# A change to a kernel

A Trainium2 kernel in Tile. Each change is traced through the code before it is run; then its result is given, and at the end why.

## The inputs

From the reference program:

~~~python
D_MODEL = 1024
BATCH = 1
SEQ = 256
DEPTH = 2
HEAD_DIM = 64
ATTN_HEADS = 8
ATTN_WIDTH = ATTN_HEADS * HEAD_DIM
GLA_HEADS = 4
GLA_DK = 64
GLA_DV = 128
GLA_K_WIDTH = GLA_HEADS * GLA_DK
GLA_V_WIDTH = GLA_HEADS * GLA_DV
GLA_GATE_RANK = 16
GLA_TAU = 16.0
GLA_CHUNK = 64
MIX_WIDTH = ATTN_WIDTH + GLA_V_WIDTH
IN_WIDTH = 3 * ATTN_WIDTH + 2 * GLA_K_WIDTH + 2 * GLA_V_WIDTH + GLA_GATE_RANK
D_FF = -(-8 * D_MODEL // (3 * 256)) * 256
ROPE_THETA = 500000.0
ROPE_DIM = HEAD_DIM // 4
DILATED_PATTERNS = ((128, 1), (512, 4), (2048, 16))
N_PATTERNS = len(DILATED_PATTERNS)
N_KEYS = DILATED_PATTERNS[0][0] // DILATED_PATTERNS[0][1] + 1
Q_BLOCK = 128
RMS_EPS = 1e-6
F32 = jnp.float32
DEPTH_2 = 1
N_HEADS_FOX = 8
N_HEADS_MOBA = 8
FOX_WIDTH = N_HEADS_FOX * HEAD_DIM
MOBA_WIDTH = N_HEADS_MOBA * HEAD_DIM
MIX_WIDTH_2 = FOX_WIDTH + MOBA_WIDTH
IN_WIDTH_2 = 3 * FOX_WIDTH + 3 * MOBA_WIDTH + N_HEADS_FOX
MOBA_BLOCK = 256
MOBA_TOPK = 3
MOBA_Q_CHUNK = 64
TOP_K = 4
def setup_inputs(seed=0):
    out = dict(first_inputs(seed))
    for name, value in second_inputs(seed + 1).items():
        if name != "x":
            out[name + "_2"] = value
    return out
def setup_inputs(seed=0):
    import zlib
    import numpy as np
    out = dict(_drawn_inputs(seed))
    spreads = {}
    factors = {'b_ada_2': 4.525,
     'g_pre_mix_2': 6.004,
     'g_post_mix_2': 5.861,
     'b_forget_2': 8.0,
     'rel_bias_2': 3.91,
     'g_pre_ffn_2': 2.726,
     'g_post_ffn_2': 8.0,
     'b_router_2': 6.478,
     'b_gate_up_2': 8.0,
     'b_down_2': 52.876}
    for name, (base, spread) in spreads.items():
        noise = np.random.default_rng([zlib.crc32(name.encode()), seed]).standard_normal(out[name].shape)
        drawn = base * np.exp(spread * noise) if base else spread * noise
        out[name] = jnp.asarray(drawn.astype(out[name].dtype))
    for name, factor in factors.items():
        out[name] = (out[name] * factor).astype(out[name].dtype)
    return out
~~~

## The kernel

This version passes the check below. Parts that the changes do not touch are left out, as marked.

~~~python
import math
from contextlib import ExitStack, contextmanager
import numpy as np
import concourse.bass as bass
import concourse.tile as tile
from concourse import mybir
F32 = mybir.dt.float32
BF16 = mybir.dt.bfloat16
F32R = mybir.dt.float32r
I32 = mybir.dt.int32
U32 = mybir.dt.uint32
AF = mybir.ActivationFunctionType
ALU = mybir.AluOpType
AX = mybir.AxisListType
PSUM = bass.MemoryType.PSUM
DRAM = bass.MemoryType.DRAM
P = 128
T = 256
D = 1024
KC = D // P
DFF = 2816
NF = DFF // P
NE = 32
NEG = -1e30
# ... lines 25 to 30 stand in the diff
NREG = 4
C_ROPE = 0
C_DIL = C_ROPE + 32
C_CAU = C_DIL + T
NCST = C_CAU + T
C_IOTA = P
def constants():
    c = np.zeros((P, NCST), np.float32)
    p = np.arange(P)
    half = 8
    inv = (np.float32(500000.0) ** (-(np.arange(half, dtype=np.float32) * np.float32(2.0)) / np.float32(16))).astype(np.float32)
    for t in range(2):
        ang = (p + P * t).astype(np.float32)[:, None] * inv[None, :]
        c[:, C_ROPE + 16 * t: C_ROPE + 16 * t + 8] = np.cos(ang)
        c[:, C_ROPE + 16 * t + 8: C_ROPE + 16 * t + 16] = np.sin(ang)
    dist = P + p[:, None] - np.arange(T)[None, :]
    mult = ((dist >= 0) & (dist <= 128)).astype(np.int64)
    mult += (dist >= 0) & (dist % 4 == 0)
    mult += (dist >= 0) & (dist % 16 == 0)
    c[:, C_DIL:C_DIL + T] = np.where(mult > 0, np.log(np.maximum(mult, 1)), NEG)
    c[:, C_CAU:C_CAU + T] = np.where(dist >= 0, 0.0, NEG)
    u = p[:, None]
    t = p[None, :]
    msk = np.zeros((P, P + 7 * 64), np.float32)
    msk[p, p] = 1
    lev = np.zeros((P, 9 * P), np.float32)
    lev[:, :P] = u > t
    lev[:, 8 * P:] = u <= t
    for i, n in enumerate(LEVELS):
        base = t // n * n
        mid = base + n // 2
        right = (t >= mid) & (u >= mid) & (u <= t)
        left = (t < mid) & (u > t) & (u < mid)
        lev[:, (1 + i) * P:(2 + i) * P] = right | left
        same = (u // n) == (t // n)
        right = (t % n >= n // 2)[0]
        msk[:, P + i * 64:P + (i + 1) * 64] = (same & (u % n < n // 2))[:, right]
    idio = np.zeros((P, 2 * P), np.float32)
    idio[p, p] = 1.0
    idio[:, C_IOTA:] = np.arange(1, P + 1)[None, :]
    d = np.arange(T)
    f = np.maximum(d, 1).astype(np.float32)
    large = 16 + (np.log(f / np.float32(16)) / np.float32(math.log(128 / 16)) * np.float32(16)).astype(np.int32)
    bucket = np.where(d < 16, d, np.minimum(large, 31))
    oh = np.zeros((P, 384), np.float32)
# ... lines 76 to 81 left out
def kernel_body(ctx, tc, I, out, stop=None, dbg=None):
    nc = tc.nc
    V, S, G, TE = nc.vector, nc.scalar, nc.gpsimd, nc.tensor
    cpool = ctx.enter_context(tc.tile_pool(name="cpool", bufs=1))
    xpool = ctx.enter_context(tc.tile_pool(name="xpool", bufs=1))
# ... lines 87 to 89 left out
    psum = dense.enter_context(tc.tile_pool(name="psum", bufs=8, space=PSUM, reuse_waits="tile"))
    dram = ctx.enter_context(tc.tile_pool(name="dram", bufs=1, space=DRAM))
    uid = [0]
    order = {}
    def nm(s):
        uid[0] += 1
        return f"{s}_{uid[0]}"
    def ps():
        return psum.tile([P, 512], F32, tag="ps", name=nm("ps"))
# ... lines 99 to 106 left out
    ident = idio[:, :P]
    mhalf = cpool.tile([P, 4], F32, name="mhalf")
    G.memset(mhalf, -0.5)
# ... lines 110 to 116 left out
    lastd = dram.tile([1, D], F32, name="lastd")
    homed = dram.tile([2, P, D], F32, name="homed")
    cumd = dram.tile([8, T], F32, name="cumd")
    def rstd_from(ss, width):
# ... lines 121 to 123 left out
        G.tensor_tensor(out=r[:, :n], in0=r[:, :n], in1=mhalf[:, :n], op=ALU.pow)
        return r
    def square_sum(src, dst, scale=1.0):
        S.activation(jpool.tile([P, 512], BF16, tag="junk", name=nm("junk"))[:, :src.shape[1]], src, AF.Square, scale=scale, accum_out=dst)
    def rstd_row(halves, junk=None):
        ss, r = small(2, "ss"), small(4, "rstd")
        for i, a in enumerate(halves):
            if junk is None:
                square_sum(a, ss[:, i:i + 1], 1.0 / 32.0)
            else:
                S.activation(junk(), a, AF.Square, scale=1.0 / 32.0, accum_out=ss[:, i:i + 1])
        G.tensor_scalar(out=r[:, :1], in0=ss[:, 0:1], scalar1=ss[:, 1:2], scalar2=EPS, op0=ALU.add, op1=ALU.add)
        G.tensor_tensor(out=r[:, :1], in0=r[:, :1], in1=mhalf[:, :1], op=ALU.pow)
        return r
    def gain(row, queue=nc.scalar):
        g = npool.tile([P, D], F32, tag="gain", name=nm("gain"), bufs=3)
        queue.dma_start(g, row.partition_broadcast(P))
        return g
    def halves(a):
        return [a[:, i * 512:(i + 1) * 512] for i in range(2)]
    def normed(t, gn, dst=None, shift=None):
        xn = dst if dst is not None else npool.tile([P, D], F32, tag="xn", name=nm("xn"), bufs=3)
        if shift is not None:
            for a, b, g in zip(halves(xn), halves(h[:, t, :]), halves(gn)):
                V.tensor_tensor(out=a, in0=b, in1=g, op=ALU.mult)
        if gn is first_gain:
# ... lines 150 to 152 left out
        else:
            r = rstd_row(halves(h[:, t, :]))
        for i, a in enumerate(halves(xn)):
            if shift is not None:
                V.scalar_tensor_tensor(a, a, r[:, 0:1], halves(shift)[i], ALU.mult, ALU.add)
            else:
                order[V] = V.scalar_tensor_tensor(a, halves(h[:, t, :])[i], r[:, 0:1], halves(gn)[i], ALU.mult, ALU.mult)
        return xn
    class Split:
# ... lines 162 to 167 left out
        def fill(self, src, groups, tok):
            for i, g in enumerate(groups):
                q = ps()
                for j in range(4):
                    TE.transpose(q[:, j * P:(j + 1) * P], src[:, (4 * i + j) * P:(4 * i + j + 1) * P], ident)
                qv = q.rearrange("p (a b) -> p a b", a=4)
                hv = self.hi[g][:, :, tok]
                order[S] = S.copy(hv, qv)
                order[V] = V.tensor_tensor(out=self.lo[g][:, :, tok], in0=qv, in1=hv.bitcast(F32), op=ALU.subtract)
    def two(a):
        return [a[:, 0:4, :], a[:, 4:8, :]]
    def toks(t):
        return slice(t * P, (t + 1) * P)
    def post_norm(t, banks, gp):
        r = rstd_row(banks)
        mg = npool.tile([P, D], F32, tag="xn", name=nm("mg"), bufs=3)
        for a, b, g in zip(halves(mg), banks, halves(gp)):
            V.tensor_tensor(out=a, in0=b, in1=g, op=ALU.mult)
        for a, b in zip(halves(h[:, t, :]), halves(mg)):
            V.scalar_tensor_tensor(a, b, r[:, 0:1], a, ALU.mult, ALU.add)
    class Piece:
        def __init__(self, raw, store=None):
            self.raw, self.store, self.w = raw, store, None
        def split(self):
            if self.w is None:
                if self.store is not None:
# ... lines 194 to 205 left out
    def mm3(o, ah, al, bh, bl, first, last):
        TE.matmul(o, lhsT=ah, rhs=bh, start=first, stop=False)
        TE.matmul(o, lhsT=al, rhs=bh, start=False, stop=False)
        order[TE] = TE.matmul(o, lhsT=ah, rhs=bl, start=False, stop=last)
# ... lines 210 to 225 left out
    def mm_tok(o, x, piece, k0, nk, ks, t):
        wh, wl = piece.split()
        for k in range(2):
            kc = k0 + k
            sl = slice(k * 512, (k + 1) * 512)
            mm3(o, x.h(kc, toks(t)), x.l(kc, toks(t)), wh[:, sl], wl[:, sl], kc == ks[0], kc == ks[1])
# ... lines 232 to 236 left out
    def side(todo, n=1):
        for _ in range(n):
            if todo:
                todo.pop(0)()
    def gemm_tok(w, c0, x, todo):
        o = [ps(), ps()]
        for i, p in enumerate(load_tok(w, c0, 0) + load_tok(w, c0, 4)):
# ... lines 244 to 247 left out
    class First:
# ... lines 249 to 254 left out
        def ready(self):
            if self.pieces is None:
# ... lines 257 to 261 left out
        def queued(self):
            with ExitStack() as st:
                for ins in self.after:
                    st.enter_context(tc.issue_after(ins))
                yield
        def run(self, x, stores, late, done):
            for p, st in zip(self.pieces[1], stores):
# ... lines 269 to 274 left out
            for t in range(2):
                o = [ps(), ps()]
                for b, pieces in zip(o, self.pieces):
                    for i, p in enumerate(pieces):
                        mm_tok(b, x, p, 2 * i, KC, (0, KC - 1), t)
                    if then is not None:
# ... lines 281 to 286 left out
    def gemm_feat(w, c0, x, evac, todo):
        for i in range(2):
            for j, p in enumerate(load_feat(w, c0 + 256 * i)):
# ... lines 290 to 293 left out
    class Out:
# ... lines 295 to 297 left out
        def load(self, g):
            return [(half, 4 * g + 2 * i, p) for half in range(2) for i, p in enumerate(load_tok(self.w, half * 512, 4 * g))]
        def front(self, x, todo):
            self.banks = [[ps(), ps()] for _ in range(2)]
# ... lines 302 to 306 left out
        def rear(self, x, t, ready=None):
            for i, (half, k0, p) in enumerate(self.back):
                mm_tok(self.banks[t][half], x, p, k0, KC, (0, KC - 1), t)
                if i == 1 and ready is not None:
                    ready()
    def attention(qT, k, v1, bias, dst):
        sa, sb, sc = [], [], []
        for u in range(4):
# ... lines 315 to 317 left out
            def scores(t=t, h0=h0, nk=nk, st=st):
                s = st["s"] = mix.tile([P, 4, T], F32, tag="s", name=nm("s"), bufs=2)
                qs = [ps()[:, :2 * nk].rearrange("p (a k) -> p a k", a=2) for _ in range(2)]
                for i in range(2):
                    for a, q in enumerate(qs):
                        rows, blk = slice(64 * a, 64 * a + 64), h0 // 2 + i
                        TE.matmul(q[:, i, :], lhsT=qT[rows, blk, toks(t)], rhs=k[rows, blk, :nk], start=True, stop=True)
                for a, q in enumerate(qs):
# ... lines 326 to 332 left out
            def transposes(t=t, st=st):
                s = st["s"]
                pT = st["pT"] = mix.tile([P, 2, 4, P], F32, tag="pT", name=nm("pT"), bufs=2)
                for kt in range(t + 1):
                    q = ps()
                    for j in range(4):
                        TE.transpose(q[:, j * P:(j + 1) * P], s[:, j, kt * P:(kt + 1) * P], ident)
                    (V.tensor_copy if kt else S.copy)(pT[:, kt].rearrange("p a b -> p (a b)"), q)
            def values(t=t, h0=h0, st=st):
                o = ps()
                ov = o[:, :4 * 65].rearrange("p (a d) -> p a d", a=4)
                for j in range(4):
                    for kt in range(t + 1):
                        TE.matmul(ov[:, j, :], lhsT=st["pT"][:, kt, j, :], rhs=v1[:, kt, h0 + j, :], start=kt == 0, stop=kt == t)
                rec = small(4, "rec")
                V.reciprocal(rec, ov[:, :, 64])
                V.tensor_tensor(out=dst[:, t, h0 * 64:(h0 + 4) * 64].rearrange("p (a d) -> p a d", a=4), in0=ov[:, :, :64],
                                in1=rec.unsqueeze(2).to_broadcast([P, 4, 64]), op=ALU.mult)
# ... lines 351 to 354 left out
    def qk_transpose(src, t, dst, scale=None):
        q = ps()
        for b in range(4):
            TE.transpose(q[:, b * P:(b + 1) * P], src[:, b * P:(b + 1) * P], ident)
        qv = q.rearrange("p (b k) -> p b k", b=4)
        if scale is None:
            S.copy(dst[:, :, toks(t)], qv)
        else:
            S.activation(dst[:, :, toks(t)], qv, AF.Copy, scale=scale)
    def rope(src, t):
# ... lines 365 to 369 left out
        V.tensor_tensor(out=a, in0=v, in1=cs[:, 0:8].unsqueeze(1).unsqueeze(1).to_broadcast(ab), op=ALU.mult)
        V.tensor_tensor(out=b, in0=v, in1=cs[:, 8:16].unsqueeze(1).unsqueeze(1).to_broadcast(ab), op=ALU.mult)
        V.tensor_tensor(out=v[:, :, 0, :], in0=a[:, :, 0, :], in1=b[:, :, 1, :], op=ALU.subtract)
        V.tensor_tensor(out=v[:, :, 1, :], in0=a[:, :, 1, :], in1=b[:, :, 0, :], op=ALU.add)
    def log_sigmoid(dst, z, shape, post):
        e = mix.tile(shape, F32, tag="pT", name=nm("lse"), bufs=2)
        V.scalar_tensor_tensor(e, z, -1.0, z, ALU.mult, ALU.min)
        S.activation(e, e, AF.Exp)
        S.activation(e, e, AF.Ln, bias=1.0)
# ... lines 379 to 381 left out
    def ada_step():
# ... lines 383 to 399 left out
        if half:
            q = ps()
            for j in range(4):
                TE.matmul(q[:, 4 * j:4 * j + 4], lhsT=m[:, j * P:(j + 1) * P], rhs=mhalf, start=True, stop=True)
            V.tensor_scalar_mul(col[:, 4 * i:4 * i + 4], q[:, 0:16].rearrange("p (a b) -> p a b", b=4)[:, :, 0], -2.0)
            if i == 5:
                q = ps()
                TE.transpose(q[0:24, :P], col, ident)
                V.tensor_tensor(out=row, in0=row, in1=q[0:24, :P], op=ALU.add)
                nc.scalar.dma_start(modd.rearrange("a (b f) -> (a b) f", f=P)[4 * g - 20:4 * g + 4], row)
    def mod_row(part, tag="xn", bufs=3):
        g = npool.tile([P, D], F32, tag=tag, name=nm("mod"), bufs=bufs)
        nc.scalar.dma_start(g, modd[part].partition_broadcast(P))
        return g
    def mixer1(lay, x, start, late, done, ready, gains):
        w = I["w_in"][lay]
        todo = []
        def tile_(shape, tag, bufs=1, dtype=F32):
            return mix.tile(shape, dtype, tag=tag, name=nm(tag), bufs=bufs)
        def f32r(tag, bufs=1, n=1024):
# ... lines 420 to 433 left out
        todo.append(start.run(x, [lambda: (f32r("big", 4), f32r("big", 4))] * 2 + [lambda: (f32r("pT", 2), f32r("pT", 2)), lambda: (f32r("A"), f32r("sr"))], late, first))
# ... lines 435 to 440 left out
        def bias(t, heads):
            b = cst[:, C_DIL + (P if t == 0 else 0):C_DIL + T]
            return b.unsqueeze(1).to_broadcast([P, 2, (t + 1) * P])
# ... lines 444 to 459 left out
        def gates():
            z = tile_([P, 512], "pT", 2)
            q = ps()
            for t in range(2):
                TE.matmul(q[:, t * T:(t + 1) * T], lhsT=lowT[:, toks(t)], rhs=wg, start=True, stop=True)
# ... lines 465 to 473 left out
        def evac_gqk(b, o):
            if b < 2:
                for a in range(2):
                    rows = slice(64 * a, 64 * a + 64)
                    S.activation(qbd[rows, b, :, a, :], o[rows].rearrange("p (t k) -> p t k", t=2), AF.Copy, scale=0.125)
# ... lines 479 to 481 left out
        E = [[tile_([P, 8 * P], "big", 4) for _ in range(2)] for _ in range(2)]
        def decays(pr, t):
            for half in range(2):
                q = ps()
                c0 = t * P + half * 512
                TE.matmul(q, lhsT=gh[:, t, toks(pr)], rhs=wlev[:, c0:c0 + 512], start=True, stop=False)
                TE.matmul(q, lhsT=gl[:, t, toks(pr)], rhs=wlev[:, c0:c0 + 512], start=False, stop=True)
# ... lines 489 to 497 left out
        def level(pr, t, i):
            Av = A[:, t, 2 * pr:2 * pr + 2, :]
            qs, ks = qbd[:, pr, t], kT[:, pr, toks(t)]
            if i < 0:
                q = ps()[:, :T]
                TE.matmul(q, lhsT=ks, rhs=qs, start=True, stop=True)
                V.copy_predicated(Av, msk[:, :P].unsqueeze(1).to_broadcast([P, 2, P]), q.rearrange("p (a k) -> p a k", a=2))
# ... lines 505 to 512 left out
            G.tensor_tensor(out=qt, in0=right(qs), in1=right(e.unsqueeze(1)).to_broadcast(half), op=ALU.mult)
# ... lines 514 to 517 left out
            V.copy_predicated(right(Av), ms.unsqueeze(1).to_broadcast(half), q.rearrange("p (a b n) -> p a b n", a=2, n=n // 2))
        def cross(pr, t):
            if t == 0:
                kx[pr] = tile_([P, P], "kx", 2)
                V.tensor_tensor(out=kx[pr], in0=kT[:, pr, toks(0)], in1=E[pr][0][:, 0:P], op=ALU.mult)
            else:
                qx = tile_([P, 2, P], "qx", 1)
                e = E[pr][1][:, 7 * P:8 * P]
                G.tensor_tensor(out=qx, in0=qbd[:, pr, 1], in1=e.unsqueeze(1).to_broadcast([P, 2, P]), op=ALU.mult)
# ... lines 527 to 540 left out
        def att_fill(t):
# ... lines 542 to 545 left out
            m.fill(att[:, t, :], (0,), toks(t))
# ... lines 547 to 559 left out
        def gla_out(t):
            q = ps()
            ov = q.rearrange("p (a d) -> p a d", a=4)
            for hd in range(4):
                if t == 1:
                    TE.matmul(ov[:, hd, :], lhsT=X[:, hd, :], rhs=gv[:, 0, toks(hd)], start=True, stop=False)
                TE.matmul(ov[:, hd, :], lhsT=A[:, t, hd, :], rhs=gv[:, t, toks(hd)], start=t == 0, stop=True)
# ... lines 567 to 570 left out
            for hd in range(4):
                V.scalar_tensor_tensor(go[t][:, toks(hd)], ov[:, hd, :], r[:, hd:hd + 1], sr[:, t, toks(hd)], ALU.mult, ALU.mult)
        def gla_fill(t):
            if t == 0:
                for part in (m.hi, m.lo):
                    part.append(tile_([P, 4, T], "pT", 2, F32R))
            m.fill(go[t], (1,), toks(t))
# ... lines 578 to 588 left out
    def ffn1(lay, x, start, late, done, ready):
        ah = ffn.tile([P, NF, T], F32R, tag="ah", name=nm("ah"))
        al = ffn.tile([P, NF, T], F32R, tag="al", name=nm("al"))
        def store():
            return [ffn.tile([P, 1024], F32R, tag="store", name=nm("store"), bufs=8) for _ in range(2)]
        def sg_tile():
            return ffn.tile([P, 512], F32, tag="sg", name=nm("sg"), bufs=2)
        def first(t, g, u):
# ... lines 597 to 599 left out
            return lambda: Split([ah[:, 0:4, :]], [al[:, 0:4, :]]).fill(a, (0,), toks(t))
        then = start.run(x, [store] * 4, late, first)
        for b in range(2, NF // 2):
            ws = [load_feat(I[name][lay], b * 256) for name in ("w_gate", "w_up")]
            for j in range(2):
                q = ps()
                for which in range(2):
                    mm_feat(q[:, which * T:(which + 1) * T], x, ws[which][j])
# ... lines 608 to 617 left out
        def mm_down(f, p, t, last=None):
            if last is None:
                last = f == NF - 1
            wh, wl = p.split()
            for half in range(2):
                sl = slice(half * 512, (half + 1) * 512)
                mm3(res[t][half], ah[:, f, toks(t)], al[:, f, toks(t)], wh[:, sl], wl[:, sl], f == 0, last)
# ... lines 625 to 639 left out
        order = list(range(NF - 4, NF)) + list(range(NF - 8, NF - 4))
        for f in order:
            mm_down(f, pieces[f], 1, f == order[-1])
            if f == order[5]:
# ... lines 644 to 647 left out
    with ExitStack() as cx:
# ... lines 649 to 665 left out
        def early():
# ... lines 667 to 678 left out
            nc.gpsimd.dma_start(toep.rearrange("p a m -> a p m"), rv.unsqueeze(1).to_broadcast([8, P, 384]))
            S.activation(cond, cond, AF.Silu)
        def finish(gpost, gpre, shift, nxt):
            def done(t, banks):
                post_norm(t, banks, gpost())
                xn = normed(t, gpre(), shift=shift() if shift else None)
                return lambda: nxt.fill(xn, (0, 1), toks(t))
# ... lines 686 to 688 left out
        with tc.issue_after(order[V].ins):
            starts[0].pieces[0][0].split()
        x.fill(xn0, (0, 1), toks(0))
        starts[0].after = [order[S].ins, order[V].ins]
# ... lines 693 to 696 left out
        late = lambda: x.fill(xn1, (0, 1), toks(1))
        for lay in range(2):
# ... lines 699 to 707 left out
            with tc.tile_pool(name="mix", bufs=1, side="right", reuse_waits="tile") as mix:
# ... lines 709 to 724 left out
            with tc.tile_pool(name="ffn", bufs=1, side="right", reuse_waits="tile") as ffn:
# ... lines 726 to 729 left out
        def mixer2(x, start, late, done):
# ... lines 731 to 738 left out
            k_a, k_b = [tile_([P, 4, T], "k", 2) for _ in range(2)]
            v1_a, v1_b = [tile_([P, 2, 8, 65], "v1", 2) for _ in range(2)]
            keep = [f32r("s", 2), f32r("s", 2), f32r("pT", 2), f32r("pT", 2)]
            mb = tile_([P, 8, T], "mb")
            fT, one, cum = [tile_([8, T], tag) for tag in ("fT", "one", "cum")]
            qT_a, qT_b = [tile_([P, 4, T], "qT", 2) for _ in range(2)]
# ... lines 745 to 761 left out
            def forget():
# ... lines 763 to 766 left out
                nc.scalar.dma_start(fb1, cumd.partition_broadcast(P))
                G.tensor_tensor(out=fb0, in0=fb1[:, :, :P], in1=cst[:, C_CAU + P:C_CAU + T].unsqueeze(1).to_broadcast([P, 8, P]), op=ALU.add)
                G.tensor_tensor(out=fb1, in0=fb1, in1=cst[:, C_CAU:C_CAU + T].unsqueeze(1).to_broadcast([P, 8, T]), op=ALU.add)
# ... lines 770 to 775 left out
            def evac_q(qT):
                return lambda b, o: S.activation(qT[:, b, :], o, AF.Copy, scale=0.125)
# ... lines 778 to 790 left out
            for t in range(2):
                m.fill(att[0][:, t, :], (0,), toks(t))
# ... lines 793 to 795 left out
            todo += [lambda: (bc[0](), bb[2](), ba[3]()), lambda: (bc[2](), bb[1]()), lambda: (bc[1](), bb[3]()), lambda: (bc[3](), m.fill(att[1][:, 0, :], (1,), toks(0)))]
# ... lines 797 to 799 left out
            def rear():
# ... lines 801 to 803 left out
                m.fill(att[1][:, 1, :], (1,), toks(1))
# ... lines 805 to 815 left out
                with tc.issue_after(order["mg"].ins):
                    slots(0)
                    spread(0, (0,))
                with tc.issue_after(order[V].ins):
# ... lines 820 to 823 left out
                with tc.issue_after(order[TE].ins):
# ... lines 825 to 829 left out
                with tc.issue_after(order[V].ins):
# ... lines 831 to 835 left out
        def late_mix(late=late):
# ... lines 837 to 847 left out
            nc.scalar.dma_start(lastd.rearrange("o (p c) -> (o p) c", c=8), gf[:, 0:8])
            rc = g["router"]
            nc.scalar.dma_start(rc[:, :KC * NE].rearrange("p (k e) -> p k e", k=KC), I["w_router"].rearrange("(k p) e -> p k e", p=P))
            nc.scalar.dma_start(rc[:, KC * NE:KC * NE + NE], I["b_router"][0].partition_broadcast(P))
# ... lines 852 to 854 left out
        def shifted_bias():
            rc, q = g["router"], ps()
            for kc in range(KC):
                TE.matmul(q[:, :NE], lhsT=g["gf"][:, 16 + kc:17 + kc].to_broadcast([P, P]), rhs=rc[:, kc * NE:(kc + 1) * NE], start=kc == 0, stop=kc == KC - 1)
            b = rc[:, KC * NE:KC * NE + NE]
            V.tensor_tensor(out=b, in0=b, in1=q[:, :NE], op=ALU.add)
        def done(t, banks):
# ... lines 862 to 865 left out
            ht, xt = halves(h[:, t, :]), halves(xm[:, t, :])
            for a, b, c in zip(halves(mg), banks, halves(g["post"])):
                order["mg"] = V.tensor_tensor(out=a, in0=b, in1=c, op=ALU.mult)
            def rest():
                for i, a in enumerate(halves(mg)):
                    V.scalar_tensor_tensor(ht[i], a, r[:, 0:1], ht[i], ALU.mult, ALU.add)
                    V.tensor_tensor(out=xt[i], in0=ht[i], in1=halves(g["pre"])[i], op=ALU.mult)
                g.setdefault("r", []).append(rstd_row(ht))
            return rest
        def columns(t):
            for c in range(0, KC, 4):
                q = ps()
                for j in range(4):
                    TE.transpose(q[:, j * P:(j + 1) * P], xm[:, t, (c + j) * P:(c + j + 1) * P], ident)
                S.copy(xf[:, c:c + 4, toks(t)], q.rearrange("p (a b) -> p a b", a=4))
        def rows(t):
            for a, b in zip(halves(xm[:, t, :]), halves(g["shift"])):
                V.scalar_tensor_tensor(a, a, g["r"][t][:, 0:1], b, ALU.mult, ALU.add)
        iot = idio[:, C_IOTA:C_IOTA + NE]
        def logits(t):
            if t == 0:
                rw = g["rw"] = npool.tile([P, 512], F32, tag="xn", name="rw", bufs=3)
                G.memset(rw[:, :P], 1.0)
                g["xt"] = [ps() for _ in range(2)]
                g["lg"] = []
            q = ps()
            for kc in range(KC):
                order[TE] = TE.matmul(q[:, :NE], lhsT=xf[:, kc, t * P:(t + 1) * P], rhs=g["router"][:, kc * NE:(kc + 1) * NE], start=kc == 0, stop=kc == KC - 1)
# ... lines 894 to 918 left out
        def onehot(dst, slot0, pm, g=None):
            order[V] = V.tensor_scalar(out=dst, in0=idio[:, C_IOTA + slot0:C_IOTA + slot0 + dst.shape[1]], scalar1=pm, scalar2=g, op0=ALU.is_equal,
                            op1=ALU.bypass if g is None else ALU.mult)
        def spread(e, ts=(0, 1)):
            for j in range(2):
                for t in ts:
# ... lines 925 to 927 left out
        def first_up(ts=(0, 1), kcs=range(KC)):
            for kc in kcs:
                for t in ts:
# ... lines 931 to 948 left out
        with tc.tile_pool(name="mix", bufs=1, side="right", reuse_waits="tile") as mix:
# ... lines 950 to 960 left out
        class Expert:
            def __init__(self, up, down, split=False, queue=nc.sync):
                self.up, self.down, self.ws, self.wd, self.split, self.queue = up, down, [], [], split, queue
            def load(self, n):
                for _ in range(n):
                    r = etile()
                    if len(self.ws) < KC:
                        order["load"] = self.queue.dma_start(r, self.up(len(self.ws)))
                        self.ws.append(r)
                    else:
                        k = len(self.wd)
# ... lines 972 to 976 left out
                        self.wd.append(r)
            def rest(self):
                self.load(KC + KC // 2 - len(self.ws) - len(self.wd))
        def expert(e):
            return Expert(lambda kc: I["w_gate_up"][e, kc * P:(kc + 1) * P, :], lambda b: I["w_down_2"][e, b * 256:(b + 1) * 256, :], e == NE - 1)
        first = expert(0)
        first.load(EARLY)
        rear()
        if stop == "mix2":
            return dump(h)
    with ExitStack() as cx:
        mo = cx.enter_context(tc.tile_pool(name="mo", bufs=2, reuse_waits="tile"))
        for t in range(2):
            nc.scalar.dma_start(homed[t], h[:, t, :])
        bb = mo.tile([P, 2, 512], F32R, name="bb", bufs=1)
        now = mo.tile([P, 9, NE], F32, name="now", bufs=1)
        qe = mo.tile([P, 2, NE], F32, name="qe", bufs=1)
        xmh = mo.tile([P, 2, D], F32R, name="xmh", bufs=1)
        xml = xpool.tile([P, 2, D], F32R, tag="xl", name="xml")
        mo2 = cx.enter_context(tc.tile_pool(name="mo2", bufs=2, reuse_waits="tile"))
        V.tensor_tensor(out=qe.rearrange("p a e -> p (a e)"), in0=ident[:, :64], in1=ident[:, 64:], op=ALU.add)
        ring3 = cx.enter_context(tc.tile_pool(name="ring3", bufs=1, reuse_waits="tile"))
        def g1(banks, xt, ws, kcs):
            for kc in kcs:
                for b in range(2):
                    for a in range(2):
                        c0 = b * D + a * 512
                        order[TE] = TE.matmul(banks[b][64 * a:64 * a + 64, :], lhsT=xt[:, kc, :], rhs=ws[kc][:, c0:c0 + 512], start=kc == 0, stop=kc == KC - 1)
        ARMS = [mybir.EngineType.PE, mybir.EngineType.Activation, mybir.EngineType.DVE]
        def load_bias():
            ball = mo.tile([P, 2, 512], F32, tag="yh", name="ball", bufs=1)
            with tc.issue_after(held):
                for i in range(2):
                    nc.sync.dma_start(ball[64 * i:64 * i + 64], I["b_gate_up"].rearrange("(b r) f -> r b f", b=2))
            S.copy(bb, ball)
            V.tensor_sub(bb[64:], ball[64:], bb[64:].bitcast(F32))
        def bias(banks, e):
            pick = mo.tile([P, 2, 64], F32R, tag="pick", name=nm("pick"), bufs=1)
            order[G] = G.tensor_copy(pick, qe[:, :, e:e + 1].to_broadcast([P, 2, 64]))
            for b in range(2):
                TE.matmul(banks[b], lhsT=pick.rearrange("p a n -> p (a n)"), rhs=bb[:, b, :], start=False, stop=False)
        def act(a, banks, gs=None):
            gl, ln = banks
            V.tensor_scalar(out=a, in0=gl, scalar1=7.0, scalar2=None, op0=ALU.min)
            order[S] = S.activation(gl, a, AF.Sigmoid, scale=1.702)
            V.tensor_scalar(out=ln, in0=ln, scalar1=7.0, scalar2=-7.0, op0=ALU.min, op1=ALU.max)
            if gs is None:
                V.tensor_tensor(out=a, in0=a, in1=gl, op=ALU.mult)
            else:
                V.scalar_tensor_tensor(a, a, gs, gl, ALU.mult, ALU.mult)
            order[V] = V.scalar_tensor_tensor(a, ln, 1.0, a, ALU.add, ALU.mult)
        def g2(a, wd, y, j):
            q = ps()
            av = a.rearrange("p (b n k) -> p b k n", b=2, k=2)
            for i in range(4):
                TE.transpose(q[:, i * P:(i + 1) * P], av[:, i // 2, i % 2, :], ident)
            aT = mo2.tile([P, 4, P], F32, tag="aT", name=nm("aT"), bufs=1)
            S.copy(aT.rearrange("p a b -> p (a b)"), q)
            qs = [ps(), ps()]
            at = [slice(64 * (b ^ j), 64 * (b ^ j) + 64) for b in range(2)]
            for f in range(KC):
                for b, q in enumerate(qs):
                    c0 = (f % 2) * D + b * 512
                    TE.matmul(q[at[b], :], lhsT=aT[:, f % 4, 64 * (f // 4):64 * (f // 4) + 64], rhs=wd[f // 2][:, c0:c0 + 512], start=f == 0, stop=f == KC - 1)
            for b, q in enumerate(qs):
                S.copy(y[0][at[b], b, :], q[at[b], :])
                V.tensor_tensor(out=y[1][at[b], b, :], in0=q[at[b], :], in1=y[0][at[b], b, :].bitcast(F32), op=ALU.subtract)
        def places():
            pT = mo2.tile([P, 2, T], F32R, tag="pT", name=nm("pT"), bufs=2)
            q = ps()
            for t in range(2):
                TE.transpose(q[:, t * P:(t + 1) * P], posf[:, t, :P], ident)
            S.copy(pT[:, 0, :], q[:, :T])
            S.copy(pT[0:64, 1, :], q[64:128, :T])
            V.tensor_copy(pT[64:128, 1, :], q[0:64, :T])
            return pT
        def slot_gates(e):
            q = ps()
            for t in range(2):
                TE.matmul(q[:, 0:2], lhsT=posf[:, t, :P], rhs=gate[:, t, e:e + 2], start=t == 0, stop=t == 1)
            gs = mo2.tile([P, 2], F32, tag="gs", name=nm("gs"), bufs=2)
            for j in range(2):
                for i, copy in enumerate((S.copy, V.tensor_copy)):
                    copy(gs[64 * i:64 * i + 64, j:j + 1], q[64 * j:64 * j + 64, j:j + 1])
            return gs
        def turned(pT, pg):
            n = pg.shape[2]
            q = ps()
            for t in range(2):
                TE.transpose(q[0:n, t * P:(t + 1) * P], pg[:, t, :], ident)
            S.copy(pT[0:n, :], q[0:n, :T])
        def sums(q, pT, y, t, b, first):
            for i in range(2):
                TE.matmul(q, lhsT=pT[:, b, toks(t)], rhs=y[i][:, b, :], start=first and i == 0, stop=i == 1)
        def combine(pT, y):
            for t in range(2):
                for b, a in enumerate(halves(acc[:, t, :])):
# ... lines 1074 to 1081 stand in the diff
                    TE.matmul(q, lhsT=ident, rhs=a, start=True, stop=False)
        def extra_xt(slot0, pm):
            op = mo.tile([P, 2, 32], F32R, tag="opos", name=nm("opos"), bufs=1)
            for t in range(2):
                onehot(op[:, t, :], slot0, pm(t))
            xt = mo2.tile([P, KC, 32], F32, tag="aT", name=nm("oxt"), bufs=1)
            q = ps()
            for kc in range(KC):
                for t in range(2):
                    for i, part in enumerate((xmh, xml)):
                        TE.matmul(q[:, 32 * kc:32 * kc + 32], lhsT=part[:, t, kc * P:(kc + 1) * P], rhs=op[:, t, :], start=t + i == 0, stop=t + i == 2)
            S.copy(xt.rearrange("p k n -> p (k n)"), q[:, :KC * 32])
            return xt
        def extra_in(a, xt, sel, ws):
            banks = [ps()[:, :256] for _ in range(2)]
            for b in range(2):
                for i in range(4):
                    TE.matmul(banks[b][32 * i:32 * i + 32, :], lhsT=sel(i // 2).to_broadcast([P, 32]),
                              rhs=bb[:, b, 256 * (i % 2):256 * (i % 2) + 256].bitcast(F32), start=True, stop=False)
            for kc in range(KC):
                for b in range(2):
                    for i in range(4):
                        c0 = b * D + 256 * i
                        TE.matmul(banks[b][32 * i:32 * i + 32, :], lhsT=xt[:, kc, :], rhs=ws[kc][:, c0:c0 + 256], start=False, stop=kc == KC - 1)
            act(a, banks)
        def combine4(pT, y):
            for t in range(2):
                for i in range(4):
                    q, r, a = ps()[:, :256], slice(32 * i, 32 * i + 32), acc[:, t, 256 * i:256 * i + 256]
                    TE.matmul(q, lhsT=pT[r, toks(t)], rhs=y[r, :], start=True, stop=True)
                    V.tensor_tensor(out=a, in0=a, in1=q, op=ALU.add)
        def copies4(v):
            return v.unsqueeze(1).to_broadcast([P, 4, 32])
        def extra_out(a, slot0, pm, gt, wd, pg=None):
            if pg is None:
                pg = mo2.tile([P, 512], F32, tag="g", name=nm("opg"), bufs=1)[:, :256]
            pg = pg.rearrange("p (a b) -> p a b", a=2)
            for t in range(2):
                V.tensor_scalar(out=pg[:, t, :].rearrange("p (a b) -> p a b", a=4), in0=copies4(idio[:, C_IOTA + slot0:C_IOTA + slot0 + 32]),
                                scalar1=pm(t), scalar2=gt(t), op0=ALU.is_equal, op1=ALU.mult)
            q = ps()
            for j in range(2):
                TE.transpose(q[:, j * P:(j + 1) * P], a.rearrange("p (n k) -> p k n", k=2)[:, j, :], ident)
            aT = mo2.tile([P, 4, P], F32, tag="aT", name=nm("oaT"), bufs=1)
            aT, oy = aT[:, :2, :], aT[:, 2:, :].rearrange("p a b -> p (a b)")
            S.copy(aT.rearrange("p a b -> p (a b)"), q[:, :256])
# ... lines 1128 to 1130 left out
            for f in range(KC):
                for i in range(4):
                    c0 = (f % 2) * D + 256 * i
                    TE.matmul(q[32 * i:32 * i + 32, :], lhsT=aT[:, f % 2, 32 * (f // 2):32 * (f // 2) + 32], rhs=wd[f // 2][:, c0:c0 + 256], start=f == 0, stop=f == KC - 1)
            S.copy(oy, q)
            combine4(oT, oy)
        def pick_up(banks=None):
            n, c = (2, 192) if banks is None else (4, P)
            if banks is None:
                banks = [ps() for _ in range(4)]
                for kc in range(KC):
                    for t in range(2):
                        for i, part in enumerate((xmh, xml)):
# ... lines 1144 to 1146 left out
            for i, q in enumerate(banks):
                (V.tensor_copy if i % 2 else S.copy)(x[:, n * i:n * i + n, :c], q[:, :n * c].rearrange("p (a b) -> p a b", a=n))
            return x
        def begin(e, w):
            banks = [psum.tile([P, 512], F32, tag="g1", name=nm("g1")) for _ in range(2)]
            xe = xt[:, :, 64 * (e % 2):64 * (e % 2) + 64]
            g1(banks, xe, w.ws, range(AHEAD))
            if e:
                bias(banks, e)
            return w, banks, xe, xt[:, :, P + 32 * (e % 2):P + 32 * (e % 2) + 32]
        def many(spare):
            most = nc.values_load(cmax[0:1, 0:1], min_val=0, max_val=2 * T)
            with tc.If(most > 96):
# ... lines 1160 to 1169 left out
                a1, pg = spare[:, :256], spare[:, 256:]
                with tc.For_i(0, NE, 1) as ei:
                    one = spool.tile([1, 1], I32, tag="ne", name="one", bufs=2)
                    V.tensor_copy(one, now[0:1, 6, 0:1])
                    with tc.If(nc.values_load(one[0:1, 0:1], min_val=0, max_val=2 * T) > 96):
                        w = Expert(lambda kc: I["w_gate_up"][bass.ds(ei, 1), kc * P:(kc + 1) * P, :].rearrange("o p f -> (o p) f"),
                                   lambda b: I["w_down_2"][bass.ds(ei, 1), b * 256:(b + 1) * 256, :].rearrange("o p f -> (o p) f"))
                        w.rest()
                        for c in range(6):
                            pm = lambda t: now[:, 7 * (c // 4) + t, 0:1]
                            extra_in(a1, extra_xt(32 * (c % 4), pm), lambda q: now[:, 4 + q, 0:1], w.ws)
                            extra_out(a1, 32 * (c % 4), pm, lambda t: now[:, 2 + t, 0:1], w.wd, pg)
                    for i in range(0, 9, 3):
                        then = mo2.tile([P, T], F32, tag="oT", name="then", bufs=1)[:, :3 * NE].rearrange("p (a e) -> p a e", a=3)
                        V.tensor_copy(then[:, :, :NE - 1], now[:, i:i + 3, 1:])
                        V.tensor_copy(now[:, i:i + 3, :NE - 1], then[:, :, :NE - 1])
                carry(fin)
                end()
        def counts(e):
            return nc.values_load_multi_w_load_instructions(cnt[0:1, e:e + NREG], engines=ARMS, min_val=0, max_val=T,
                                                            skip_runtime_bounds_check_because="they are compared with constants and nothing else")[1]
        xt = pick_up(g["xt"])
        dense.close()
        psum = ctx.enter_context(tc.tile_pool(name="psum2", bufs=4, space=PSUM))
        first.rest()
        nxt = begin(0, first)
        with tc.issue_after(order[TE].ins):
            ahead = places(), slot_gates(0)
            ns = counts(0)
        y = last = None
        for e in range(NE):
            j = e % 2
            w, banks, xe, xs = nxt
            if e % NREG == 0 and e:
                ns = later
            n = ns[e % NREG]
            if j == 0:
                pT, gs = ahead
            if j and e + 1 < NE:
                spread(e + 1)
            if e == 0:
                nw = expert(1)
                nw.load(len(RING2) - KC - KC // 2)
                held = order["load"].ins
# ... lines 1214 to 1220 stand in the diff
                nw.rest()
            a = mo2.tile([P, 512], F32, tag="g", name=nm("g"), bufs=1)
            act(a, banks, gs[:, j:j + 1])
            if e == 0:
                with tc.issue_after(order[S].ins), tc.issue_after(order[V].ins):
                    for t in range(2):
                        S.copy(xmh[:, t, :], xm[:, t, :])
                        V.tensor_sub(xml[:, t, :], xm[:, t, :], xmh[:, t, :].bitcast(F32))
                acc = xpool.tile([P, 2, D], F32, tag="xh", name="acc")
                G.memset(acc, 0.0)
            more = mo2.tile([P, 256], F32, tag="og", name=nm("og"), bufs=1)
            pm, gt = (lambda t: posm[:, t, e:e + 1]), (lambda t: gate[:, t, e:e + 1])
            sel = lambda q: qe[:, q, e:e + 1]
            if e:
                with tc.If(n > 64):
                    extra_in(more, xs if e > 1 else extra_xt(64, pm), sel, w.ws)
# ... lines 1237 to 1243 stand in the diff
                cmax = spool.tile([1, 1], I32, tag="ne", name="cmax", bufs=2)
                V.scalar_tensor_tensor(cmax, cnt[0:1, 0:1], 32.0, cnt[0:1, NE:NE + 1], ALU.add, ALU.max)
            with tc.issue_after(through):
                if e % NREG == NREG // 2 and e + NREG // 2 < NE:
                    later = counts(e + NREG // 2)
                if j and e + 1 < NE:
                    xt = pick_up()
                    ahead = places(), slot_gates(e + 1)
                if j == 0:
                    if last is not None:
                        combine(*last)
                    if e == NE // 2:
                        g4, bd = [mo.tile([P, 2, 512], F32, tag=tag, name=nm(tag), bufs=1) for tag in ("yh", "yl")]
                        g4, bd = g4[:, :, :P], bd[:, 0, :256]
                        gT = mo2.tile([P, T], F32, tag="oT", name="gT", bufs=1)
                        nc.scalar.dma_start(bd, I["b_down"])
                        for t in range(2):
                            G.tensor_copy(g4[:, t, :].rearrange("p (a b) -> p a b", a=4), copies4(gate[:, t, :]))
                        turned(gT, g4)
# ... lines 1263 to 1270 stand in the diff
                    extra_out(more, 64, pm, gt, w.wd)
                    if e + 1 == NE:
                        carry(fin, True)
            if e + 1 < NE:
                nxt = begin(e + 1, nw)
            if j:
                last = pT, y
        place = turn[0]
        def end():
# ... lines 1280 to 1288 stand in the diff
            for t in range(2):
                for a, b, o in zip(halves(res[:, t, :]), halves(home[:, t, :]), halves(out[t * P:(t + 1) * P, :])):
                    V.scalar_tensor_tensor(a, a, r[t][:, 0:1], b, ALU.mult, ALU.add)
                    nc.sync.dma_start(o, a)
        end()
        many(spare)
def quarters(b):
    return b.reshape(b.shape[0], 4, -1).transpose(1, 0, 2).reshape(4 * b.shape[0], -1)
def layout(inputs):
    a = {k: np.ascontiguousarray(v) for k, v in inputs.items()}
    return {
        "x": a["x"][0], **constants(), "c": a["c_2"][0].reshape(KC, P).T,
        "gmix": np.concatenate([a["attn_out_norm"], a["gla_out_norm"]], 1), "mix_pre_norm": a["mix_pre_norm"], "ffn_pre_norm": a["ffn_pre_norm"],
        "g_pre_mix": a["g_pre_mix_2"], "g_pre_ffn": a["g_pre_ffn_2"],
        "mix_post_norm": a["mix_post_norm"], "ffn_post_norm": a["ffn_post_norm"], "w_in": a["w_in"],
        "gla_w_gate_up": a["gla_w_gate_up"], "gla_b_gate": a["gla_b_gate"], "w_out": a["w_out"], "w_gate": a["w_gate"],
        "w_up": a["w_up"], "w_down": a["w_down"], "w_ada": a["w_ada_2"][0], "b_ada": a["b_ada_2"], "g_post_mix": a["g_post_mix_2"],
        "w_in_2": a["w_in_2"][0], "b_forget": a["b_forget_2"], "rel_bias": a["rel_bias_2"], "w_out_2": a["w_out_2"][0],
        "g_post_ffn": a["g_post_ffn_2"], "w_router": a["w_router_2"][0], "b_router": a["b_router_2"],
        "w_gate_up": a["w_gate_up_2"][0], "b_gate_up": quarters(a["b_gate_up_2"][0]), "w_down_2": a["w_down_2"][0], "b_down": quarters(a["b_down_2"][0]),
    }
_OUTS = [((T, D), "float32")]
def kernel(**inputs):
    import concourse.bacc as _bacc
    from concourse.bass_utils import run_bass_kernel_spmd as _run
    nc = _bacc.Bacc("TRN2", target_bir_lowering=False, num_devices=1)
    arrays, aps = {}, {}
    for name, a in layout(inputs).items():
        a = np.ascontiguousarray(a)
        arrays[f"in_{name}_dram"] = a
        aps[name] = nc.dram_tensor(f"in_{name}_dram", a.shape, mybir.dt.from_np(a.dtype), kind="ExternalInput").ap()
    out = nc.dram_tensor("out_0_dram", (T, D), F32, kind="ExternalOutput").ap()
    with tile.TileContext(nc) as tc:
        with ExitStack() as ctx:
            kernel_body(ctx, tc, aps, out)
    r = _run(nc, [arrays], core_ids=[0])
    return r.results[0]["out_0_dram"].reshape(1, T, D)
~~~

## The check

Each version is built for the chip and then run in the instruction-level simulator with its race detector on. The run must end, and the outputs must be finite and agree with the reference within bounds. A version can fail by a data race, a semaphore race, a deadlock, NaN or inf, wrong values, a read of memory that it has not written, or a refusal by the build. The simulator fills memory that was never written with NaN and refuses most reads of bytes that still belong to an earlier tile. Tile gives a tile its slot at its first write; tiles of one tag take their slots in the order in which the code first writes them, while other ready work may be reordered; a deadlock over slots is found when the kernel is built.

## Change 1, to the kernel above

~~~diff
--- before.py
+++ after.py
@@ -25,6 +25,7 @@
 EPS = 1e-6
 LEVELS = (128, 64, 32, 16, 8, 4, 2)
 AHEAD = 2
+MIDWAY = 5
 HOME = 99
 RING2 = (-1, 0, 1, -1, 2, 3, 4, 5, 6, 7, -1, -1, 8, 9, 10, 11, 12, HOME)
 EARLY = 10
@@ -1074,8 +1075,8 @@
                     q = ps()
                     sums(q, pT, y, t, b, True)
                     V.tensor_tensor(out=a, in0=a, in1=q, op=ALU.add)
-        def carry(banks, again=False):
-            for t in range(2):
+        def carry(banks, again=False, ts=(0, 1)):
+            for t in ts:
                 for a, q in zip(halves(acc[:, t, :]), banks[t]):
                     if again:
                         TE.matmul(q, lhsT=ident, rhs=a, start=False, stop=True)
@@ -1214,7 +1215,14 @@
                 load_bias()
                 g1(banks, xe, w.ws, range(AHEAD, KC - 1))
                 bias(banks, 0)
-            g1(banks, xe, w.ws, range(KC - 1 if e == 0 else AHEAD, KC))
+            if e + 1 == NE:
+                g1(banks, xe, w.ws, range(AHEAD, MIDWAY))
+                fin = [[psum.tile([P, 512], F32, tag=tag, name=nm("fin")) for _ in range(2)] for tag in ("g1", "ps")]
+                with tc.issue_after(order[TE].ins):
+                    carry(fin, ts=(0,))
+                    g1(banks, xe, w.ws, range(MIDWAY, KC))
+            else:
+                g1(banks, xe, w.ws, range(KC - 1 if e == 0 else AHEAD, KC))
             through = order[TE].ins
             if e + 1 < NE:
                 nw = expert(e + 1) if e else nw
@@ -1237,7 +1245,12 @@
             if e + 1 == NE:
                 gp2 = mo.tile([P, KC * 192], F32, tag="xt", name="gp2", bufs=1)
                 gp2, spare = gp2[:, :D], gp2[:, D:D + 512]
-                nc.scalar.dma_start(gp2, lastd[0].partition_broadcast(P))
+                nc.scalar.dma_start(gp2[0:1, :], lastd)
+                with tc.issue_after(through):
+                    for a in halves(gp2):
+                        q = ps()
+                        TE.matmul(q, lhsT=mhalf[0:1, 0:1].to_broadcast([1, P]), rhs=a[0:1, :], start=True, stop=True)
+                        S.activation(a, q, AF.Copy, scale=-2.0)
                 home = etile().rearrange("p (t d) -> p t d", t=2)
                 for t in range(2):
                     nc.sync.dma_start(home[:, t, :], homed[t])
@@ -1263,8 +1276,7 @@
                         combine4(gT, bd)
                     y = [mo.tile([P, 2, 512], F32R, tag=tag, name=nm(tag), bufs=1) for tag in ("yh", "yl")]
                 if e + 1 == NE:
-                    fin = [[psum.tile([P, 512], F32, tag="g1", name=nm("fin")) for _ in range(2)] for _ in range(2)]
-                    carry(fin)
+                    carry(fin, ts=(1,))
             g2(a, w.wd, y, j)
             if e:
                 with tc.If(n > 64):
@@ -1280,9 +1292,12 @@
             r = []
             turn[0] = place
             res = etile().rearrange("p (t d) -> p t d", t=2)
+            pT, y = last
+            for b in range(2):
+                for i in range(2):
+                    for t in range(2):
+                        TE.matmul(fin[t][b], lhsT=pT[:, b, toks(t)], rhs=y[i][:, b, :], start=False, stop=i == 1)
             for t in range(2):
-                for b, q in enumerate(fin[t]):
-                    sums(q, *last, t, b, False)
                 r.append(rstd_row(fin[t], lambda: mo2.tile([P, 512], F32, tag="g", name=nm("junk"), bufs=1)))
                 for a, q, g in zip(halves(res[:, t, :]), fin[t], halves(gp2)):
                     V.tensor_tensor(out=a, in0=q, in1=g, op=ALU.mult)
~~~

### Trace

1. The hunks, in order.
 - Hunk 1 adds the constant `MIDWAY = 5`.
 - Hunk 2 gives `carry` a parameter `ts=(0, 1)` that limits which `t` it handles.
 - Hunk 3 splits the `g1` of expert 31 into kc 2..4 and 5..7. It creates `fin` early, with two banks of tag "g1" for t=0 and two of tag "ps" for t=1. `carry(fin, ts=(0,))` goes between the two parts, behind `issue_after(order[TE].ins)`.
 - Hunk 4 replaces the 128-row broadcast DMA into `gp2` by a DMA of one row. A K=1 matmul and a ScalarE copy per half follow, with the loop header `for a in halves(gp2):`.
 - Hunk 5 drops the old creation of `fin` and carries only t=1 there.
 - Hunk 6 reorders the last matmuls in `end` to b, i, t.

2. Hunk 3, coverage of kc. `begin(31, nw)` issued kc 0..1 with `range(AHEAD)`. Now `range(2, 5)` and `range(5, 8)` follow, so kc 2..7 are each run once, and `stop=kc == KC - 1` falls in the second part. `order[TE]` at the `with` is the kc=4 matmul, because `g1` sets it. `through` is read after the second part, so it is the kc=7 matmul. This closes.

3. Hunk 3, banks. The pool `psum2` has `bufs=4` and two tags: 4 + 4 = 8 banks. Tag "g1" goes round by pairs: expert 28 in slots 0,1, expert 29 in 2,3, expert 30 in 0,1, expert 31 in 2,3. `fin[0]` then takes 0,1, which are free after `act` of expert 30, an instruction traced one trip earlier that waits for nothing of expert 31. There is no cycle.

4. Do two "ps" banks held by `fin[1]` starve the rest? They get slots at their first write, in `carry(fin, ts=(1,))`, which leaves two. After that, `g2` uses one bank for transposes, freed by `S.copy(aT...)`, then `qs = [ps(), ps()]`: two at once. `extra_out` uses one at a time in its printed lines; `extra_in` in `many` uses two, after the single bank of `extra_xt` has been copied out. Every need is at most two. Lines 1128 to 1130 and 1160 to 1169 are left out and cannot be counted. On the printed lines this closes.

5. Is `acc` final when t=0 is carried early? `combine(*last)` runs only for `j == 0`, so the last one is at e=30, and the `combine4` of expert 30 is traced before `begin(31)`. Expert 31's own `extra_out` can change `acc` later; then `carry(fin, True)` covers both t. With `again` it first issues `start=False, stop=True`, and the line after the `if` reissues `start=True, stop=False`, which discards the old sum. By the Trainium skill's page on PSUM, a `first_mm` matmul clears the bits of its own 2 KiB bank and overwrites; each `fin` tile has a bank to itself, so no neighbour's open group is disturbed. This closes.

6. Hunk 4, the row DMA. `lastd` is `[1, D]` and `gp2[0:1, :]` is `[1, 1024]`; the shapes agree. `lastd` is written by the DMA in `late_mix`. Tag "xt" has one slot, so the write waits until the old `xt` has been read for the last time, by the `g1` and `extra_in` traced before it. Rows 1..127 of `gp2` are not read before ScalarE writes them.

7. Hunk 4, the matmul. `mhalf[0:1, 0:1]` is -0.5 and fp32, broadcast to `[1, P]`; `a[0:1, :]` is fp32, K=1, 512 columns, one bank. The product is -0.5·gain on all partitions, and `scale=-2.0` restores the gain. The ScalarE write to `a` covers row 0, which the matmul read; it also reads `q`, the output of that matmul, so it comes after. The operands are legal and the value of `gp2` is right.

8. Hunk 4, the loop variable. Which `a` do later lines mean? The trip sets `a = mo2.tile([P, 512], F32, tag="g", ...)` and `act(a, banks, gs[:, j:j + 1])` fills it with the gated activation. The block `if e + 1 == NE:` stands directly in the body of `for e in range(NE):`, not in a nested function, so `for a in halves(gp2):` rebinds that same name. After the two trips `a` is `gp2[:, 512:1024]`.

9. Does anything set `a` again before it is used? The lines between are the `home` DMAs, `cmax`, the `with tc.issue_after(through):` block and the `carry` call. Inside `carry` and `combine` the name is local to the function. The block at `e == NE // 2` sets `g4`, `bd` and `gT`, not `a`, and does not run at e=31. The next use is `g2(a, w.wd, y, j)`, with e=31 and j=1.

10. What does `g2` then compute? `a.rearrange("p (b n k) -> p b k n", b=2, k=2)` accepts `[P, 512]`, so the build has no reason to refuse. The transposes read gain values, the same on every partition, and multiply them by expert 31's down weights. The results go into `y` at `at = [slice(64 * (b ^ 1), ...)]`, the half that belongs to expert 31. The true activation tile is never read. Tile orders the transposes behind the ScalarE write, so all is written, finite and free of a race, but wrong.

11. Does the fault reach the output? `last = pT, y`, and `end` multiplies `pT[:, b, toks(t)]` with `y`. `pT` selects the tokens routed to expert 31; 256 tokens with `TOP_K = 4` over 32 experts give 32 on average. The gate was folded into the lost tile by `gs`, so it is lost too. The factor 8.0 on `g_post_ffn_2` makes the substitute a large, unrelated input. Only an expert 31 with no token would hide it, and no printed line makes it empty.

12. Hunk 6. For each `fin[t][b]` the sum over i=0,1 is unchanged and `stop` falls at i=1. `pT, y = last` makes local names in `end`, assigned before use. `many` calls `carry(fin)` and `end()` again with the default `ts`, which rebuilds both t. This closes, and the wrong `y` is used in both calls.

13. Weighing. Banks, slots, accumulation groups and the broadcast of the gain all hold on the printed lines. The one fault is the rebound `a`, which is certain on every schedule since it is fixed while the code is traced. It gives finite values at every token that expert 31 serves within its 64 main slots, and the final RMS norm does not remove them. The forecast is a run that ends, with a mismatch against the reference.

Verdict before the run: it gives wrong values (chance of passing: 4 in 100).

### Result

The version deadlocked.

~~~text
DeadlockException: Deadlock detected!
Tile ps_2919_17460 (needed by I-17403, BassTileLoopBlock from kernel.py::1172) is waiting for a slot of tag 'ps' of pool 'psum2' (bufs=4); only 2 of that tag's slots are held (by fin_2869_17114, fin_2870_17115), but this control-flow block can't start until as many are free as its body uses.
If the tiles on a line above must be live at the same time, raise bufs= for their tag or give some of them another tag.
  line 1336, in kernel: with tile.TileContext(nc) as tc:
~~~

## Trying a fix

The message says that the loop block at line 1172, `tc.For_i` in `many`, waits for "ps" slots of `psum2`: of `bufs=4`, two are held by `fin_2869` and `fin_2870`. Those are `fin[1]`, moved to "ps" by `for tag in ("g1", "ps")`. They stay live past the loop, because `carry(fin)` and `end()` follow it, so the free two never become the four that the block wants at its start. Step 4 counted tiles live at once, not that reservation. The repair keeps `fin` out of "ps". Tag "g1" has four slots: `fin[0]` takes expert 30's pair, `fin[1]` expert 31's pair after `act`. More `bufs` would exceed eight banks. Step 8's rebound `a` is a second fault, mended by renaming.

~~~diff
--- before.py
+++ after.py
@@ -1218,5 +1218,5 @@
             if e + 1 == NE:
                 g1(banks, xe, w.ws, range(AHEAD, MIDWAY))
-                fin = [[psum.tile([P, 512], F32, tag=tag, name=nm("fin")) for _ in range(2)] for tag in ("g1", "ps")]
+                fin = [[psum.tile([P, 512], F32, tag="g1", name=nm("fin")) for _ in range(2)] for _ in range(2)]
                 with tc.issue_after(order[TE].ins):
                     carry(fin, ts=(0,))
@@ -1248,8 +1248,8 @@
                 nc.scalar.dma_start(gp2[0:1, :], lastd)
                 with tc.issue_after(through):
-                    for a in halves(gp2):
+                    for line in halves(gp2):
                         q = ps()
-                        TE.matmul(q, lhsT=mhalf[0:1, 0:1].to_broadcast([1, P]), rhs=a[0:1, :], start=True, stop=True)
-                        S.activation(a, q, AF.Copy, scale=-2.0)
+                        TE.matmul(q, lhsT=mhalf[0:1, 0:1].to_broadcast([1, P]), rhs=line[0:1, :], start=True, stop=True)
+                        S.activation(line, q, AF.Copy, scale=-2.0)
                 home = etile().rearrange("p (t d) -> p t d", t=2)
                 for t in range(2):
~~~

All four "ps" slots are again free for the loop, as before the change. `carry(fin, ts=(0,))` needs only expert 30's banks; `carry(fin, ts=(1,))` is traced after `act` has released expert 31's, so "g1" closes at four without a cycle. With the loop variable renamed, `g2` reads the activation tile. The remaining risk is a fault in left-out lines or in the one-row gain path, which the build never reached; this weighs little. Chance of passing: 87 in 100.

The patched version passed the check.

The run confirms that `fin` on tag "g1" and the renamed loop variable pass together; no run tested the rename alone, and the patched version was not run on a chip. The patch cures the fault for the check. It gives up a `carry` of t=1 that need not wait for `act` to release expert 31's banks. "never reached" is false: tracing had passed the gain lines.

## Why change 1 failed

The deciding rule comes from the message: a control-flow block "can't start until as many are free as its body uses". A tile used both before and after the loop keeps its slot out of that count. The original kernel was protected by tag "g1" on all of `fin`, from which the loop's printed lines take nothing.

The second fault follows from Python: a `for` in the same function body rebinds its name for the later lines, until one of them sets it again.

On a chip. The build stops while the instructions are being ordered, so no program exists and nothing reaches a chip.

The trace in hindsight. Step 4 went wrong. It asked the right question, then closed with "Every need is at most two", counting banks live at one moment, as if the loop could pass its banks round one by one. It assumed without checking that a loop claims slots like straight-line code.

The printed code showed `carry(fin)` and `end()` after the `For_i` in `many`, and a body that takes two banks in `extra_in` besides those of `extra_xt`, `extra_out` and `combine4`. Step 12 looked at these two calls and checked only values.

Step 13 repeated the false close when it said that banks and slots hold and that the rebound `a` is the one fault. It forecast a run that ends; the build stopped first. The fault of steps 8 to 10 follows from the code but was never run by itself; the patched version does not have it, because its loop variable has another name.

To carry over. When a tile that is used before and after a control-flow block, such as a dynamic loop, but not in it, has a tag that the block's body also uses, subtract its held slots from `bufs` and compare the rest with what the whole body needs before it starts, not with what straight-line code needs at one moment.
